# A change to a kernel

A Trainium2 kernel in Tile. Each change is traced through the code before it is run; then its result is given, and at the end why.

## The inputs

From the reference program:

~~~python
D_MODEL = 4096
BATCH = 1
SEQ = 256
DEPTH = 1
HEAD_DIM = 128
N_HEADS = D_MODEL // HEAD_DIM
N_HEADS_A = N_HEADS // 2
N_HEADS_B = N_HEADS - N_HEADS_A
D_A = N_HEADS_A * HEAD_DIM
D_B = N_HEADS_B * HEAD_DIM
D_MIX = D_A + D_B
DILATED_PATTERNS = ((128, 1), (512, 4), (2048, 16))
Q_BLOCK = 128
NSA_KV_HEADS = 2
NSA_GROUP = N_HEADS_B // NSA_KV_HEADS
D_KV_B = NSA_KV_HEADS * HEAD_DIM
CMP_BLOCK = 32
CMP_STRIDE = 16
CMP_HIDDEN = 2 * HEAD_DIM
SLC_BLOCK = 64
SLC_TOP = 16
SLC_LOCAL = 2
WIN_B = 512
NORM_EPS = 1e-6
kernel_name = 'hybrid_dilated_nsa_block'
_drawn_inputs = setup_inputs
def setup_inputs(seed: int = 0) -> dict:
    key = jax.random.key(seed)
    ks = jax.random.split(key, 14)
    d_in = sum(_in_widths())
    f = CMP_BLOCK * HEAD_DIM
    nrm = jax.random.normal
    return {
        'x': nrm(ks[0], (BATCH, SEQ, D_MODEL), jnp.float32),
        'norm_g': 1.0 + 0.02 * nrm(ks[1], (DEPTH, D_MODEL), jnp.float32),
        'w_in': nrm(ks[2], (DEPTH, D_MODEL, d_in), jnp.float32) * D_MODEL ** -0.5,
        'cmp_k_pe': 0.1 * nrm(ks[3], (DEPTH, CMP_BLOCK, HEAD_DIM), jnp.float32),
        'cmp_k_w1': nrm(ks[4], (DEPTH, f, CMP_HIDDEN), jnp.float32) * f ** -0.5,
        'cmp_k_w2': nrm(ks[5], (DEPTH, CMP_HIDDEN, HEAD_DIM), jnp.float32) * CMP_HIDDEN ** -0.5,
        'cmp_v_pe': 0.1 * nrm(ks[6], (DEPTH, CMP_BLOCK, HEAD_DIM), jnp.float32),
        'cmp_v_w1': nrm(ks[7], (DEPTH, f, CMP_HIDDEN), jnp.float32) * f ** -0.5,
        'cmp_v_w2': nrm(ks[8], (DEPTH, CMP_HIDDEN, HEAD_DIM), jnp.float32) * CMP_HIDDEN ** -0.5,
        'out_g_a': 1.0 + 0.02 * nrm(ks[9], (DEPTH, D_A), jnp.float32),
        'out_g_b': 1.0 + 0.02 * nrm(ks[10], (DEPTH, D_B), jnp.float32),
        'w_out': nrm(ks[11], (DEPTH, D_MIX, D_MODEL), jnp.float32) * D_MIX ** -0.5,
        'final_g': 1.0 + 0.02 * nrm(ks[12], (D_MODEL,), jnp.float32),
    }
def setup_inputs(seed=0):
    import zlib
    import numpy as np
    out = dict(_drawn_inputs(seed))
    spreads = {}
    factors = {'norm_g': 3.205,
     'cmp_k_pe': 8.0,
     'out_g_a': 30.867,
     'out_g_b': 32.096,
     'final_g': 8.297,
     'cmp_v_pe': 5.465}
    for name, (base, spread) in spreads.items():
        noise = np.random.default_rng([zlib.crc32(name.encode()), seed]).standard_normal(out[name].shape)
        drawn = base * np.exp(spread * noise) if base else spread * noise
        out[name] = jnp.asarray(drawn.astype(out[name].dtype))
    for name, factor in factors.items():
        out[name] = (out[name] * factor).astype(out[name].dtype)
    return out
~~~

## The kernel

This version passes the check below. Parts that the changes do not touch are left out, as marked.

~~~python
import math
from collections import deque
from contextlib import ExitStack
import numpy as np
import concourse.bass as bass
import concourse.tile as tile
from concourse import mybir
from concourse._compat import with_exitstack
F32 = mybir.dt.float32
F32R = mybir.dt.float32r
BF16 = mybir.dt.bfloat16
AF = mybir.ActivationFunctionType
OP = mybir.AluOpType
AX = mybir.AxisListType
P = 128
SEQ = 256
NT = SEQ // P
DM = 4096
KT = DM // P
HD = 128
NH = 16
DH = NH * HD
CW = 512
G4 = 4
NG = KT // G4
NCHUNK = 26
OUT_AT = [(i * CW, CW) for i in range(7)] + [(7 * CW, CW // 2), (7 * CW + CW // 2, CW // 2)]
W_KW = 22 * CW
W_GATE = 27 * CW
NGATE = 48
NC = 15
CST, CBL = 16, 32
Q = 32
HID = 256
EPS = 1e-6
WARM = 13
NKP = KT // 2
FAST = [1, 0, 1, 1, 0, 1, 1, 0, 1, 1, 0, 1, 0, 1, 0, 0]
FIRST = [0, 0, 1, 1, 0, 1, 1, 0, 1, 1, 0, 1, 0, 1, 0, 0]
SCALE = HD ** -0.5
BIG = 3.0e38
SLOPES = [float(np.exp2(np.float32(-8.0 * (h + 1) / NH))) for h in range(NH)]
SPAN = P + 2 * P
CP = 16
O_W, O_W0, O_C, O_S = 0, P, 2 * P, 2 * P + CP
N_B = O_S + 2 * P
N_B0 = 2 * P + CP
N_CONST = 2 * SPAN + N_B0 + N_B + P
def _constants():
    i = np.arange(P)[:, None]
    blocks = []
    for name in ("da", "mult"):
        for m in range(NT):
            d = (m * P + i) - np.arange((m + 1) * P)[None, :]
            c = ((d >= 0) & (d <= 128)) * 1.0
            c = c + ((d >= 0) & (d % 4 == 0)) + ((d >= 0) & (d % 16 == 0))
            blocks.append(np.where(c > 0, d, BIG) if name == "da" else c)
    keys = np.arange(P)
    ends = np.where(np.arange(CP) < NC, np.arange(CP) * CST + CBL - 1, 10 * SEQ)
    for m in range(NT):
        cols = [keys, ends, keys] if m == 0 else [P + keys, keys, ends, keys, P + keys]
        d = (m * P + i) - np.concatenate(cols)[None, :]
        blocks.append(np.where(d >= 0, d, BIG))
    blocks.append(np.eye(P))
    return np.concatenate(blocks, 1).astype(np.float32)
@with_exitstack
def hybrid_trunk(ctx: ExitStack, tc: tile.TileContext, a: dict):
    nc = tc.nc
    PS = bass.MemoryType.PSUM
    def opened(stack, name, bufs, **kw):
        return stack.enter_context(tc.tile_pool(name=name, bufs=bufs, reuse_waits="tile", **kw))
# ... lines 72 to 74 left out
    room = {}
    def mm3(out, lh, ll, rh, rl, start=True, stop=True):
        nc.tensor.matmul(out, lh, rh, start=start, stop=False)
        nc.tensor.matmul(out, lh, rl, start=False, stop=False)
        nc.tensor.matmul(out, ll, rh, start=False, stop=stop)
    def split_to(h, l, src, scale=None):
        if scale is None:
            nc.scalar.activation(h, src, AF.Copy)
            nc.vector.tensor_sub(l, src, h.bitcast(F32))
        else:
            nc.scalar.activation(h, src, AF.Copy, scale=scale)
            nc.vector.scalar_tensor_tensor(l, src, scale, h.bitcast(F32), op0=OP.mult, op1=OP.subtract)
    def rsqrt_mean(out, ss, width):
        t = room["work"].tile(list(out.shape), F32, name="rsq")
        nc.vector.tensor_scalar(t, ss, 1.0 / width, EPS, op0=OP.mult, op1=OP.add)
        nc.gpsimd.tensor_tensor(out, t, nhalf[:, : out.shape[1]], op=OP.pow)
    g_in = cst.tile([P, KT], F32, name="g_in")
    nhalf = cst.tile([P, 2], F32, name="nhalf")
    nc.vector.memset(nhalf, -0.5)
    ones = cst.tile([P, 1], F32, name="ones")
    nc.vector.memset(ones, 1.0)
    ident = cst.tile([P, P], F32, name="ident")
    g_out = cst.tile([P, KT], F32, name="g_out")
    K = {}
    QK = 8
    xh, xl = [], []
    x_raw = {}
    def load_xT(piece):
        q, half = divmod(piece, 2)
        if half == 0:
            xh.append(big.tile([P, QK, SEQ], F32R, name=f"xh{q}", tag="x", bufs=8))
            xl.append(big.tile([P, QK, SEQ], F32R, name=f"xl{q}", tag="x", bufs=8))
        t = x_raw[piece] = room["o"].tile([P, G4, SEQ], F32, name="xp", tag="o", bufs=8)
# ... lines 108 to 111 left out
                    nc.sync.dma_start(g_in, a["norm_g"])
        elif piece == 1:
            for j in range(0, G4, 2):
                nc.sync.dma_start(t[:, j : j + 2], a["xT"][piece, :, j : j + 2])
        else:
            nc.sync.dma_start(t, a["xT"][piece])
    def split_x(k):
        (q, i), (piece, j) = divmod(k, QK), divmod(k, G4)
        split_to(xh[q][:, i], xl[q][:, i], x_raw[piece][:, j], g_in[:, k : k + 1])
    x_nat = {}
    ssx = cst.tile([P, NT, 4], F32, name="ssx")
    def load_x_nat(i):
        m, q = divmod(i, 4)
        t = x_nat[i] = room["work"].tile([P, DM // 4], F32, name="xn", tag="xn", bufs=4)
        nc.sync.dma_start(t, a["x"][m * P : (m + 1) * P, q * DM // 4 : (q + 1) * DM // 4])
    def square_x(i):
        m, q = divmod(i, 4)
        t = x_nat.pop(i)
        nc.scalar.activation(t, t, AF.Square, accum_out=ssx[:, m, q : q + 1])
    rstd = cst.tile([P, NT], F32, name="rstd")
    def token_rms():
        s = room["work"].tile([P, NT], F32, name="ss")
        nc.vector.reduce_sum(s, ssx, axis=AX.X)
        rsqrt_mean(rstd, s, DM)
    sops = {}
    def add_blocks(s, a11, a12, a21, a22):
        nc.vector.scalar_tensor_tensor(s[:, 0], a21, -1.0, a22, op0=OP.mult, op1=OP.subtract)
        nc.vector.scalar_tensor_tensor(s[:, 1], s[:, 0], -1.0, a11, op0=OP.mult, op1=OP.subtract)
        nc.vector.tensor_tensor(s[:, 2], a11, a21, op=OP.subtract)
        nc.vector.tensor_tensor(s[:, 3], a12, s[:, 1], op=OP.subtract)
    minus_g = cst.tile([P, KT], F32, name="minus_g")
    def sum_blocks(i):
        if not FAST[i]:
            return
        k = 2 * i
        r1, r2 = x_raw[i // 2][:, k % G4], x_raw[i // 2][:, k % G4 + 1]
        a22 = room["work"].tile([P, P], F32, name="a22", tag="a22")
        nc.scalar.activation(a22, r2[:, P:], AF.Copy, scale=g_in[:, k + 1 : k + 2])
        s = sops[i] = room["work"].tile([P, 4, P], F32, name="st", tag="st")
        m1 = minus_g[:, k : k + 1]
        nc.vector.scalar_tensor_tensor(s[:, 0], r1[:, P:], m1, a22, op0=OP.mult, op1=OP.subtract)
        nc.vector.scalar_tensor_tensor(s[:, 1], r1[:, :P], m1, s[:, 0], op0=OP.mult, op1=OP.subtract)
        nc.vector.tensor_tensor(s[:, 2], a22, s[:, 1], op=OP.subtract)
        nc.vector.scalar_tensor_tensor(s[:, 3], r2[:, :P], g_in[:, k + 1 : k + 2], s[:, 1], op0=OP.mult, op1=OP.subtract)
    def split_sums(i):
        if FAST[i]:
            s = sops[i]
            t = room["sums"].tile([P, 2, 4, P], F32R, name=f"sum{i}")
            split_to(t[:, 0], t[:, 1], s)
            sops[i] = t
    def sums():
        nc.vector.tensor_scalar_mul(minus_g, g_in, -1.0)
        fast = [i for i in range(NKP) if FAST[i]]
        for n in range(len(fast) + 1):
            if n < len(fast):
                sum_blocks(fast[n])
            if n > 0:
                split_sums(fast[n - 1])
            yield
    tasks = deque()
    def advance():
        while tasks:
            t = tasks.popleft()
            try:
                next(t)
                tasks.appendleft(t)
                return
            except StopIteration:
                pass
    units = []
    chunks = []
    def add_chunk(srcs, width, lhs, done, before=None, pace=0.5):
        chunks.append((width, lhs, done, before, pace))
        n = KT // len(srcs)
        for g, src in enumerate(srcs):
            units.append((src, width, g * n, n, len(chunks) - 1))
    staged, splitted = {}, {}
    def stage_unit(u):
        src, width, k0, n, c = units[u]
        t = room["stage"].tile([P, n, width], F32, name="w", tag="w")
        if room["first"] and u == 0:
            for j, e in ((0, 1), (1, 2), (2, 4)):
                nc.scalar.dma_start(t[:, j:e], src[:, j:e])
        elif room["first"] and u < 4:
            for j in range(0, n, 2):
                nc.sync.dma_start(t[:, j : j + 2], src[:, j : j + 2])
        else:
            nc.sync.dma_start(t, src)
        staged[u] = t
    def split_unit(u, half):
# ... lines 202 to 204 left out
        h = room["split"].tile([P, n, width], F32R, name="wh", tag="wh")
        l = room["split"].tile([P, n, width], F32R, name="wl", tag="wl")
# ... lines 207 to 215 left out
    LOOK, LOOK_HELD = 2, 4
    def split_held(u, half, i):
        t = staged[u]
        n, width = 4, units[u][1]
        if i < 5:
            hl = room["held"].tile([P, 2, n, width], F32R, name="ehl", tag="ehl", bufs=5)
            h, l = hl[:, 0], hl[:, 1]
        else:
            h = room["split"].tile([P, n, width], F32R, name="eh", tag="wh")
            l = room["split"].tile([P, n, width], F32R, name="el", tag="wl")
        split_to(h, l, t[:, half * n : (half + 1) * n])
        splitted[u, half] = (h, l)
    hooks = {}
    def warm_up():
        idle = room["work"].tile([P, CW], BF16, name="idle", tag="st")
        nc.vector.memset(idle, 0.0)
        warm = room["psm"].tile([P, CW], F32, name="warm", tag="ps")
        for _ in range(WARM):
            nc.tensor.matmul(warm, idle[:, :P], idle, start=True, stop=True)
        first = room["work"].tile([P, 1], F32, name="first", bufs=1)
        nc.scalar.activation(first, ones, AF.Exp)
    def run_stream(begin=None, last=False, ordered=None):
        subs = [(u, s) for u in range(len(units)) for s in range(2)]
        n_st = n_sp = 0
        credit = 0.0
        ps = None
        first = room["first"]
        held_chunk = len(chunks) - 1 if last else None
        held = len(subs) - 8 if last else len(subs)
        for i, (u, s) in enumerate(subs):
            while True:
                if n_st < len(units) and n_st <= u + (2 if i else 0):
                    if first and n_st < 8:
                        load_xT(n_st)
# ... lines 250 to 256 left out
                    if first and n_st == 6:
                        early_loads()
                elif n_sp < len(subs) and n_sp <= i + (LOOK_HELD if n_sp >= held else LOOK) and subs[n_sp][0] < n_st:
                    if units[subs[n_sp][0]][4] == held_chunk:
                        if n_sp == len(subs) - 8:
                            open_held()
                        split_held(*subs[n_sp], n_sp - len(subs) + 8)
                    else:
                        split_unit(*subs[n_sp])
# ... lines 266 to 280 left out
            if k0 == 0 and s == 0:
                if before:
                    before()
                ps = [room["acc"].tile([P, CW], F32, name="acc", tag="acc") for _ in range(NT)]
            if c == held_chunk:
                wh, wl = splitted[u, s]
                for j in range(n):
                    h, l = lhs(k0 + n * s + j, 0)
                    mm3(ps[0][:, :width], h, l, wh[:, j], wl[:, j], start=(i == len(subs) - 8 and j == 0),
                        stop=(i == len(subs) - 1 and j == n - 1))
                for _ in range(2):
                    advance()
                continue
            wh, wl = splitted.pop((u, s))
            for j in range(n):
                k = k0 + n * s + j
                for m in range(NT):
                    h, l = lhs(k, m)
                    mm3(ps[m][:, :width], h, l, wh[:, j], wl[:, j], start=(k == 0), stop=(k == KT - 1))
                if k == KT - 1:
                    done(ps)
                if (c, k) in hooks:
                    hooks[c, k]()
                credit = min(credit + pace * width / CW, 2.0)
                while credit >= 1.0 and tasks:
                    credit -= 1.0
                    advance()
        if not last:
            return
        while tasks:
            advance()
        done(ps, 0)
        for i, (u, s) in enumerate(subs[-8:]):
            wh, wl = splitted.pop((u, s))
            k0, n = units[u][2:4]
            n //= 2
            for j in range(n):
                h, l = lhs(k0 + n * s + j, 1)
                mm3(ps[1][:, :width], h, l, wh[:, j], wl[:, j], start=(i == 0 and j == 0), stop=(i == 7 and j == n - 1))
        done(ps, 1)
    B12, B22, B11, B21 = range(4)
    T3, T1, T2, T4 = range(4)
    IN_PLACES, IN_BANKS = ("f0", "t", "w", "p", "f1"), ("p5", "p1", "p2", "p4", "p6", "p7", "p3", "e")
    OUT_PLACES, OUT_BANKS = ("f1", "t", "p", "f0", "w"), ("p7", "p1", "p6", "p5", "p4", "p2", "p3", "e")
    def run_pairs(w_src, dcs, lhs_of, sops, begin, places, names, out=False, later={}):
        fast, plain = [[i for i in range(NKP) if FAST[i] == f] for f in (1, 0)]
        plain.append(fast.pop())
        steps = [(0, (fast if f else plain).pop(0), f) for f in FIRST]
        steps += [(d, i, FAST[i]) for d in range(1, len(dcs)) for i in range(NKP)]
        N = len(steps)
        place, prev, used = [], [], {"f0": -3, "f1": -2, "p": -1}
        for n, (d, i, f) in enumerate(steps):
            x = "p" if not f and used["p"] <= n - 2 else min(("f0", "f1"), key=used.get)
            place.append(x)
            prev.append(used[x])
            used[x] = n
        LOADS = 3
        hl = {}
        for x in places:
            if x == "t":
                sums_b = room["pairs"].tile([P, 4, CW], F32, name="bt")
            elif x == "w":
                raw = [room["pairs"].tile([P, 4, CW], F32, name=f"bw{i}") for i in range(LOADS)]
            else:
                hl[x] = room["pairs"].tile([P, 2, 4 if x == "p" else 7, CW], F32R, name="b" + x)
        def load(n):
            if n < N:
                d, i, _ = steps[n]
                w, (g, half) = raw[n % LOADS], divmod(i, 2)
                ks = slice(2 * half, 2 * half + 2)
                c0, c1 = dcs[d][0]
                nc.sync.dma_start(w[:, B11 : B21 + 1], w_src[c0, g][:, ks])
                nc.sync.dma_start(w[:, B12 : B22 + 1], w_src[c1, g][:, ks])
        def split_blocks(n):
            w, t = raw[n % LOADS], sums_b
            h, l = hl[place[n]][:, 0], hl[place[n]][:, 1]
            if steps[n][2]:
                nc.scalar.activation(h[:, :3], w[:, B22:], AF.Copy)
                nc.vector.tensor_tensor(t[:, T3 : T1 + 1], w[:, B22 : B11 + 1],
                                        w[:, B12 : B12 + 1].to_broadcast([P, 2, CW]), op=OP.subtract)
                nc.scalar.activation(h[:, 3:5], t[:, T3 : T1 + 1], AF.Copy)
                nc.vector.tensor_add(t[:, T2], w[:, B22], t[:, T1])
                nc.vector.tensor_sub(t[:, T4], w[:, B21], t[:, T2])
                nc.scalar.activation(h[:, 5:], t[:, T2:], AF.Copy)
                nc.vector.tensor_sub(l[:, :3], w[:, B22:], h[:, :3].bitcast(F32))
                nc.vector.tensor_sub(l[:, 3:], t, h[:, 3:].bitcast(F32))
            else:
                split_to(h[:, :4], l[:, :4], w)
            load(n + LOADS)
        def block(i, row, col):
            return lhs_of(2 * i + col, row)
        def put_sums(d, ps, banks):
            dst = [scratch(dcs[d][1][c])[:, m] for c, m in ((0, 0), (1, 0), (0, 1), (1, 1))]
            for b in banks:
                t = room["parts"].tile([P, CW], F32, name="parts", tag="parts", bufs=8)
                nc.scalar.activation(t, ps[b], AF.Copy)
                for c in {"p1": (0, 1, 2, 3), "p5": (1, 3), "p6": (1, 2, 3), "p7": (2, 3),
                          "p2": (0,), "p3": (1,), "p4": (2,), "e": (3,)}[b]:
                    if b == "p1" and not out:
                        nc.gpsimd.dma_start(dst[c], t)
                    else:
                        nc.gpsimd.dma_start(dst[c], t, accum_op=OP.add)
        kept, resid = {}, {}
        def part():
            return room["parts"].tile([P, CW], F32, name="parts", tag="parts", bufs=8)
        def load_residual(d):
            for c, m in ((0, 0), (1, 0), (0, 1), (1, 1)):
                t = resid[f"c{m + 1}{c + 1}"] = part()
                c0 = dcs[d][0][c] * CW
                nc.gpsimd.dma_start(t, a["x"][m * P : (m + 1) * P, c0 : c0 + CW])
        def keep_first(ps):
            t = kept["c11"] = part()
            nc.scalar.activation(t, ps["p1"], AF.Copy)
            for x, y, bank in (("c12", "c11", "p6"), ("c21", "c12", "p7"), ("c22", "c21", "p5")):
                t = kept[x] = part()
                nc.vector.tensor_add(t, kept[y], ps[bank])
            nc.vector.tensor_add(kept["c12"], kept["c12"], ps["p5"])
            for x in resid:
                nc.vector.tensor_add(kept[x], kept[x], resid[x])
        def keep_rest(ps):
            for x, bank in (("c12", "p3"), ("c11", "p2"), ("c21", "p4"), ("c22", "e")):
                nc.vector.tensor_add(kept[x], kept[x], ps[bank])
            return kept
        split = 0
        def split_on(n):
            nonlocal split
            while split < N and split <= n + 3 and prev[split] <= n:
                split_blocks(split)
                split += 1
        for n in range(LOADS):
            load(n)
        for split in range(2):
            split_blocks(split)
        split = 2
        begin()
        split_on(-1)
        for n, (d, i, f) in enumerate(steps):
            if n % NKP == 0:
                ps = {b: room["banks"].tile([P, CW], F32, name=b) for b in names} if d == 0 else dict(ps)
                started = set()
            if out and d == len(dcs) - 1 and n % NKP == NKP // 2:
                load_residual(d)
            h, l = hl[place[n]][:, 0], hl[place[n]][:, 1]
            def product(bank, lhs, b, end=False):
                mm3(ps[bank], *lhs, h[:, b], l[:, b], start=bank not in started, stop=end)
                started.add(bank)
            if f:
                s = lambda j: (sops[i][:, 0, j], sops[i][:, 1, j])
                e = not any(k for _, _, k in steps[n + 1 : n - n % NKP + NKP])
                raws, sums = -B22, 3
                for bank, lhs, b in (
# ... lines 432 to 434 left out
                ):
                    product(bank, lhs, b, e and bank in ("p1", "p5", "p6", "p7"))
                if e and d == len(dcs) - 1:
                    keep_first(ps)
                elif e:
                    put_sums(d, ps, ("p1", "p7", "p5", "p6"))
            else:
                e = n % NKP == NKP - 1
                for bank, row, cols in (("p3", 0, (B12, B22)), ("p2", 0, (B11, B21)), ("p4", 1, (B11, B21)), ("e", 1, (B12, B22))):
                    for col, b in enumerate(cols):
                        product(bank, block(i, row, col), b, e and col == 1)
                if e and d == len(dcs) - 1:
                    return lambda: keep_rest(ps)
                if e:
                    put_sums(d, ps, ("p3", "p2", "p4", "e"))
# ... lines 450 to 452 left out
    def x_lhs(k, m):
        q, j = divmod(k, QK)
        return xh[q][:, j, m * P : (m + 1) * P], xl[q][:, j, m * P : (m + 1) * P]
    st = {}
    scr = {}
    def scratch(key, width=CW):
        if key not in scr:
            scr[key] = dram.tile([P, NT, width], F32, name=f"scr_{key}")
        return scr[key]
    def fetch(key, width=CW):
        t = room["zq"].tile([P, NT, width], F32, name="fetched", tag="qk", bufs=2)
        nc.sync.dma_start(t, scratch(key))
        return t
    def divide(t):
        for m in range(NT):
            nc.vector.tensor_scalar_mul(t[:, m], t[:, m], rstd[:, m : m + 1])
    def evict_away(key, width=CW):
        def done(ps):
            t = room["ev"].tile([P, NT, width], F32, name="away", tag="ev", bufs=3)
            for m in range(NT):
                nc.scalar.activation(t[:, m], ps[m][:, :width], AF.Copy, scale=rstd[:, m : m + 1])
            nc.sync.dma_start(scratch(key, width), t)
        return done
    def split_values(src):
        v = room["work"].tile([P, NT, 4, 2, HD], F32R, name="va", tag="n", bufs=2)
        for m in range(NT):
            split_to(v[:, m, :, 0], v[:, m, :, 1], src[:, m].rearrange("p (j d) -> p j d", j=4), rstd[:, m : m + 1])
        return v
    def transposed(src, key, scale=None):
        if key == "ka":
            hl = room["work"].tile([P, 2, 4, SEQ], F32R, name="kaT", tag="n", bufs=2)
            h, l = hl[:, 0], hl[:, 1]
        else:
            h = room["work"].tile([P, 4, SEQ], F32R, name=key + "Th", tag="qTh", bufs=1)
            l = room["work"].tile([P, 4, SEQ], F32R, name=key + "Tl", tag="qTl", bufs=1)
        for pair in range(2):
            pt = room["psm"].tile([P, 2, NT, P], F32, name="pt", tag="ps")
# ... lines 490 to 499 left out
    def o_tiles(which):
        if which not in o_sb:
            o_sb[which] = [room["o"].tile([P, NT, DH // 2], F32, name=f"o_{which}{q}", tag="o", bufs=4) for q in range(2)]
            o_sb["ss" + which] = cst.tile([P, NT, 4], F32, name="ss" + which)
        return o_sb[which]
    def o_at(which, c0, n):
        q, at = divmod(c0, DH // 2)
        return o_tiles(which)[q][:, :, at : at + n]
    def split_psum(pt, n, nm):
        h = room["work"].tile([P, CW], F32R, name=nm + "h", tag="pTh", bufs=2)
        l = room["work"].tile([P, CW], F32R, name=nm + "l", tag="pTl", bufs=2)
        split_to(h[:, :n], l[:, :n], pt[:, :n])
        return h, l
    def pipeline(units, stages, at):
        for t in range(len(units) + at[-1]):
            for f, d in reversed(list(zip(stages, at))):
                if 0 <= t - d < len(units):
                    f(units[t - d])
            yield
            yield
    def attend_a(hg):
        vsrc, qsrc = st.pop("va"), st.pop("qa")
        v = split_values(vsrc)
        ksrc = fetch(f"k{hg}")
# ... lines 524 to 537 left out
        o_tiles("a")
        parts = [slice(0, P), slice(P, SPAN)]
        live = {}
        def scores(j):
            s = room["psm"].tile([P, SPAN], F32, name="s", tag="ps")
            mm3(s[:, :P], qh[:, j, :P], ql[:, j, :P], kh[:, j, :P], kl[:, j, :P])
            mm3(s[:, P:], qh[:, j, P:], ql[:, j, P:], kh[:, j], kl[:, j])
            n = room["zq"].tile([P, SPAN], F32, name="n", tag="zt", bufs=4)
            nc.vector.scalar_tensor_tensor(n, K["DA"], SLOPES[hg * 4 + j], s, op0=OP.mult, op1=OP.subtract)
            mn = room["work"].tile([P, NT], F32, name="mn", tag="mn", bufs=4)
            den = room["work"].tile([P, NT], F32, name="den", tag="den", bufs=4)
            for m in range(NT):
                nc.vector.tensor_reduce(mn[:, m : m + 1], n[:, parts[m]], axis=AX.X, op=OP.min)
            for m in range(NT):
                nc.scalar.activation(n[:, parts[m]], n[:, parts[m]], AF.Exp, bias=mn[:, m : m + 1], scale=-1.0)
                nc.vector.scalar_tensor_tensor(n[:, parts[m]], n[:, parts[m]], 1.0, K["MULT"][:, parts[m]],
                                               op0=OP.mult, op1=OP.mult, accum_out=den[:, m : m + 1])
            rden = room["work"].tile([P, NT], F32, name="rden", tag="rden", bufs=4)
            nc.vector.reciprocal(rden, den)
            live[j] = (n, rden)
        def turn(j):
            n, rden = live[j]
            pt = room["psm"].tile([P, SPAN], F32, name="pt", tag="ps")
            for b in range(3):
                nc.tensor.transpose(pt[:, b * P : (b + 1) * P], n[:, b * P : (b + 1) * P], ident)
            live[j] = (*split_psum(pt, SPAN, "pa"), rden)
        def values(j):
            ph, pl, rden = live.pop(j)
            head = hg * 4 + j
            po = room["pso"].tile([P, NT, 2, HD], F32, name="po", tag="po")
# ... lines 568 to 573 left out
            t = room["work"].tile([P, NT, 2, HD], F32, name="ot", tag="c3", bufs=1)
# ... lines 575 to 579 left out
    def square_sums(which, hg):
        for m in range(NT):
            junk = room["zq"].tile([P, CW], F32, name="junk", tag="zt", bufs=4)
            nc.scalar.activation(junk, o_at(which, hg * CW, CW)[:, m], AF.Square,
                                 accum_out=o_sb["ss" + which][:, m, hg : hg + 1])
    def rms_of(which):
        s = room["work"].tile([P, NT], F32, name="so")
        nc.vector.reduce_sum(s, o_sb["ss" + which], axis=AX.X)
        r = cst.tile([P, NT], F32, name="ro" + which)
        rsqrt_mean(r, s, DH)
        o_sb["r" + which] = r
    yh, yl, turned = [None] * 4, [None] * 4, set()
    waiting, finished, gated = [("a", 0)], set(), set()
    def gate(which, i, sz):
        r = o_sb["r" + which]
        for m in range(NT):
            ys = o_at(which, i * CW, CW)[:, m]
            nc.vector.scalar_tensor_tensor(ys, ys, r[:, m : m + 1], sz[m], op0=OP.mult, op1=OP.mult)
        gated.add((which, i))
        yield
    def mixer_done(which):
# ... lines 601 to 605 left out
        def load():
            z = todo.pop(0)
            sz = [room["zq"].tile([P, CW], F32, name="sz", tag="zt", bufs=4) for m in range(NT)]
            for m in range(NT):
                nc.sync.dma_start(sz[m], scratch(f"z{z[0]}{z[1]}")[:, m])
            loaded.append((z, sz))
        load()
        if todo:
            load()
        for _ in range(3):
            yield
        while loaded:
            z, sz = loaded.popleft()
            for m in range(NT):
# ... lines 620 to 625 left out
    def gate_z(which, i):
        def done(ps):
            sz = [room["zq"].tile([P, CW], F32, name="sz", tag="zt", bufs=4) for m in range(NT)]
            last = which in finished and "b" in finished
            for m in range(NT):
                nc.scalar.activation(sz[m], ps[m], AF.Silu if last else AF.Copy, scale=rstd[:, m : m + 1])
            if last:
                tasks.appendleft(gate(which, i, sz))
            else:
                for m in range(NT):
                    nc.sync.dma_start(scratch(f"z{which}{i}")[:, m], sz[m])
                waiting.append((which, i))
        return done
    def turn_y(which, f0):
        q, j0 = divmod(f0 + (NH if which == "b" else 0), QK)
        if yh[q] is None:
            yh[q] = big.tile([P, QK, SEQ], F32R, name=f"yh{q}", tag="x", bufs=8)
            yl[q] = big.tile([P, QK, SEQ], F32R, name=f"yl{q}", tag="x", bufs=8)
        pt = room["psm"].tile([P, 2, NT, P], F32, name="pt", tag="ps")
        n = [o_at(which, (f0 + j) * P, P) for j in range(2)]
        for j in range(2):
            for m in range(NT):
                nc.tensor.transpose(pt[:, j, m], n[j][:, m], ident)
        k = q * QK + j0
        for j in range(2):
            nc.scalar.activation(n[j], pt[:, j], AF.Copy, scale=g_out[:, k + j : k + j + 1])
        n = o_at(which, f0 * P, 2 * P).rearrange("p m (j t) -> p j m t", j=2)
        h, l = [x[q][:, j0 : j0 + 2].rearrange("p j (m t) -> p j m t", m=NT) for x in (yh, yl)]
        split_to(h, l, n)
        turned.update((k, k + 1))
        yield
    y_sops = {}
    def sum_y(which, f0):
        i = (f0 + (NH if which == "b" else 0)) // 2
        if FAST[i]:
            n = o_at(which, f0 * P, 2 * P)
            s = room["res0"].tile([P, 4, P], F32, name="st", tag="st", bufs=2)
            add_blocks(s, n[:, 0, :P], n[:, 0, P:], n[:, 1, :P], n[:, 1, P:])
            yield
            t = y_sops[i] = room["sums"].tile([P, 2, 4, P], F32R, name=f"ysum{i}")
            split_to(t[:, 0], t[:, 1], s)
        yield
    B = {}
    def open_b():
        B["gates"] = room["work"].tile([P, NT, NGATE], F32, name="gates", bufs=1)
        B["kch"] = room["work"].tile([P, 2, CP], F32R, name="kch", bufs=1)
        B["kcl"] = room["work"].tile([P, 2, CP], F32R, name="kcl", bufs=1)
        B["vc3"] = room["work"].tile([3 * Q, 2, HD], F32R, name="vc3", bufs=1)
    w1, small = {}, {}
    def load_w1(i):
        if i < 8:
            w1[i] = room["o"].tile([P, 2 * 4, HID], F32, name="w1", tag="o", bufs=4)
            nc.sync.dma_start(w1[i], a[f"cmp_{'kv'[i // 4]}_w1"][i % 4])
    def load_small(which):
        pe = room["work"].tile([P, CBL], F32, name="pe", tag="pe", bufs=2)
        nc.sync.dma_start(pe, a[f"cmp_{'kv'[which]}_pe"])
        w2 = room["zq"].tile([P, 2, HD], F32, name="w2", tag="zt", bufs=4)
        nc.sync.dma_start(w2, a[f"cmp_{'kv'[which]}_w2"])
        small[which] = pe, w2
    def compress(t, which):
        tT = room["zq"].tile([P, 2, NT, P], F32, name="cT", tag="zt", bufs=4)
        pt = room["psm"].tile([P, 2, NT, P], F32, name="pt", tag="ps")
        for g in range(2):
            for m in range(NT):
                c0 = which * 2 * HD + g * HD
                nc.tensor.transpose(pt[:, g, m], t[:, m, c0 : c0 + HD], ident)
        nc.scalar.activation(tT, pt, AF.Copy)
        if which == 1:
            st["va"], st["qa"] = fetch("v0"), fetch("q0")
        pe, w2 = small.pop(which)
        w2h = room["work"].tile([P, 2, HD], F32R, name="w2h", tag="pTh", bufs=2)
        w2l = room["work"].tile([P, 2, HD], F32R, name="w2l", tag="pTl", bufs=2)
        yield
        bhl = room["o"].tile([P, CBL, 2, 2, NC], F32R, name="bhl", tag="o", bufs=4)
        bt = room["work"].tile([P, CBL, 2, NC], F32, name="bt", tag="qTh", bufs=1)
# ... lines 701 to 708 left out
        ph = room["pso"].tile([4 * NC, 2, HID], F32, name="ph", tag="po")
        ready = {}
        for grp in range(9):
            if grp < 8:
                w = room["work"].tile([P, 2, 4, HID], F32R, name="w1hl", tag="n", bufs=2)
# ... lines 714 to 720 left out
            if grp > 0:
                w = ready.pop(grp - 1)
                for j in range(4):
                    l = (grp - 1) * 4 + j
# ... lines 725 to 727 left out
        halves = room["work"].tile([4 * NC, HID], F32, name="halves", tag="pTh", bufs=2)
# ... lines 729 to 731 left out
        pt = room["psm"].tile([P, 2, 2, 2 * NC], F32, name="pt", tag="ps")
# ... lines 733 to 735 left out
        x = room["work"].tile([P, 2, 2 * NC], F32, name="gx", tag="gx", bufs=1)
        u = room["work"].tile([P, 2, 2 * NC], F32, name="gu", tag="gu", bufs=1)
# ... lines 738 to 745 left out
        hh = room["work"].tile([P, 2, 2 * NC], F32R, name="hh", tag="hh", bufs=1)
        hl = room["work"].tile([P, 2, 2 * NC], F32R, name="hl", tag="hl", bufs=1)
# ... lines 748 to 751 left out
        if which == 0:
            pk = room["psm"].tile([P, 2, NC], F32, name="pk", tag="ps")
# ... lines 754 to 756 left out
            kc = room["work"].tile([P, 2, CP], F32, name="kc", tag="kc", bufs=1)
# ... lines 758 to 760 left out
        else:
            for g in range(2):
                wide = room["zq"].tile([P, 2, 3, Q], F32, name="wide", tag="zt", bufs=4)
# ... lines 764 to 766 left out
                rh = room["work"].tile([P, 2, 3 * Q], F32R, name="rh", tag="pTh", bufs=2)
                rl = room["work"].tile([P, 2, 3 * Q], F32R, name="rl", tag="pTl", bufs=2)
                split_to(rh, rl, wide.rearrange("p f i c -> p f (i c)"))
                pv = room["psm"].tile([3 * Q, HD], F32, name="pv", tag="ps")
# ... lines 771 to 775 left out
    def start_b():
        for s in "hl":
            st["kT" + s] = room["kv"].tile([P, 2, N_B], F32R, name="kT" + s, tag="kT" + s)
        v = room["kv"].tile([P, 2, NT, 2, 2 * HD], F32R, name="vB", tag="v")
# ... lines 780 to 782 left out
        def put_k(br, t):
            pt = room["psm"].tile([P, 2, NT, P], F32, name="pt", tag="ps")
            for g in range(2):
                for m in range(NT):
                    nc.tensor.transpose(pt[:, g, m if br == 0 else 1 - m], t[:, m, g * HD : (g + 1) * HD], ident)
            at = O_S if br == 0 else O_W
            split_to(st["kTh"][:, :, at : at + SEQ], st["kTl"][:, :, at : at + SEQ],
                     pt.rearrange("p g m t -> p g (m t)"))
        def put_v(br, t):
            split_to(st["vBh"][:, :, br], st["vBl"][:, :, br], t)
        sel, kw = st.pop("sel"), st.pop("kw")
        put_k(1, kw)
        divide(sel)
# ... lines 796 to 808 left out
    def attend_b(hg):
        for _ in range(0 if hg else 3):
            yield
        qb = st.pop("qb")
        divide(qb)
        yield
# ... lines 815 to 827 left out
    def attend_half(hg, m):
# ... lines 829 to 835 left out
        n = room["work"].tile([P, 4, N_B + CP], F32, name="nb", tag="n", bufs=2)
# ... lines 837 to 840 left out
        den = room["work"].tile([P, 4, 2], F32, name="den", tag="den", bufs=4)
        live = {}
        def scores(j):
            for a0, a1 in cuts:
                s = room["psm"].tile([P, a1 - a0], F32, name="s", tag="ps")
                mm3(s, qh[:, j, ms], ql[:, j, ms], kh[:, g, a0:a1], kl[:, g, a0:a1])
                nc.vector.scalar_tensor_tensor(n[:, j, a0:a1], K["DB"][m][:, a0 - lo : a1 - lo], SLOPES[hg * 4 + j], s,
                                               op0=OP.mult, op1=OP.subtract)
            mn = room["work"].tile([P, 2], F32, name="mn", tag="mn", bufs=4)
            nc.vector.tensor_reduce(mn, both[:, j], axis=AX.X, op=OP.min)
            for i, sec in enumerate(sections):
                nc.scalar.activation(n[:, j, sec], n[:, j, sec], AF.Exp, bias=mn[:, 1 - i : 2 - i], scale=-1.0,
                                     accum_out=den[:, j, i : i + 1])
        def shares(j):
            nc.vector.reciprocal(den[:, j : j + 2], den[:, j : j + 2])
            nc.vector.tensor_mul(den[:, j : j + 2], den[:, j : j + 2], gt[:, j : j + 2, 1:3])
        def weigh(j):
            for i, sec in enumerate(sections):
                nc.vector.tensor_scalar_mul(n[:, j, sec], n[:, j, sec], den[:, j, i : i + 1])
        def compressed():
            c = n[:, :, O_C:O_S]
            mc = room["work"].tile([P, 4], F32, name="mc", tag="mc", bufs=2)
            dc = room["work"].tile([P, 4], F32, name="dc", tag="dc", bufs=2)
# ... lines 864 to 872 left out
            c3 = live["c"] = room["work"].tile([P, 4, 3, Q], F32, name="c3", tag="c3", bufs=1)
# ... lines 874 to 880 left out
        def turn(i):
            at, rows, _, vl = blocks[i]
            pt = room["psm"].tile([P, 4, P], F32, name="pt", tag="ps")
# ... lines 884 to 889 left out
            h = room["work"].tile([P, CW], F32R, name="pbh", tag="pTh", bufs=2)
# ... lines 891 to 895 left out
            else:
                l = room["work"].tile([P, CW], F32R, name="pbl", tag="pTl", bufs=2)
                split_to(h, l, flat)
                live["p", i] = (h, l)
        def values(i):
            if i == 0:
                live["o"] = room["pso"].tile([P, CW], F32, name="po", tag="po")
            _, _, vh, vl = blocks[i]
            ph, pl = live.pop(("p", i))
            if vl is None:
                nc.tensor.matmul(live["o"], vh, ph, start=False, stop=False)
            else:
                mm3(live["o"], vh, vl, ph, pl, start=i == 0, stop=i == len(blocks) - 1)
        for j in range(5):
            if j < 4:
# ... lines 911 to 918 left out
            yield
        for i in range(len(blocks) + 1):
            if i < len(blocks):
                turn(i)
            if i > 0:
                values(i - 1)
            yield
        oT = room["zq"].tile([P, 4, P], F32, name="oT", tag="zt", bufs=4)
        nc.scalar.activation(oT.rearrange("p j t -> p (j t)"), live["o"], AF.Copy)
        yield
        pt = room["psm"].tile([P, 4, P], F32, name="pt", tag="ps")
# ... lines 930 to 933 left out
        junk = room["zq"].tile([P, CW], F32, name="junk", tag="zt", bufs=4)
        nc.scalar.activation(junk, flat, AF.Square, accum_out=ss[:, m, hg : hg + 1])
        yield
    def y_lhs(k, m):
        while k not in turned:
            advance()
        q, j = divmod(k, QK)
        return yh[q][:, j, m * P : (m + 1) * P], yl[q][:, j, m * P : (m + 1) * P]
    res = {}
    NOUT = 9
    ssr = cst.tile([P, NT, NOUT], F32, name="ssr")
    def load_x(pool, i):
        c0, width = OUT_AT[i]
        xr = room[pool].tile([P, NT, width], F32, name="xr", tag="xr", bufs=1 if i == 0 else 2)
        nc.gpsimd.dma_start(xr, a["x"][:, c0 : c0 + width].rearrange("(m p) c -> p m c", p=P))
        return xr
    def load_gf(pool, width):
        gf = room[pool].tile([P, width], F32, name="gf", bufs=1)
        src = a["final_g"]
        nc.gpsimd.dma_start(gf, bass.AP(tensor=src.tensor, offset=src.offset, ap=[[0, P], [1, width]]))
        return gf
    def square_r(pool, r, m, i):
        junk = room[pool].tile([P, r.shape[-1]], F32, name="junk", tag="junk", bufs=1 if i == 0 else 2)
        nc.scalar.activation(junk, r, AF.Square, scale=DM ** -0.5, accum_out=ssr[:, m, i : i + 1])
    def res_at(i, m):
        c0, width = OUT_AT[i]
        q, at = divmod(c0, DM // 2)
        if (q, m) not in res:
            res[q, m] = room["o"].tile([P, DM // 2], F32, name=f"r{q}{m}", tag="o", bufs=4)
        return res[q, m][:, at : at + width]
    def first_chunk(xr, gf):
        for m in range(NT):
            r = xr[:, m]
            square_r("res0", r, m, 0)
            nc.vector.tensor_mul(r, r, gf)
        nc.gpsimd.dma_start(scratch("r0"), xr)
    def gf_at(i):
        c0, width = OUT_AT[i]
        return res["gf"][:, c0 : c0 + width]
    taken = set()
    def fetch_chunk(i):
        for m in range(NT):
            nc.gpsimd.dma_start(res_at(i, m), scratch(f"r{i}")[:, m])
        yield
    def take_chunk(i, kept=None):
        for m in range(NT):
            r = res_at(i, m)
            src = r if kept is None else kept[m]
            square_r("zq", src, m, i)
            nc.vector.tensor_mul(r, src, gf_at(i))
            taken.add((i, m))
            yield
    def out_chunk(i):
        def before():
            res["in", i] = load_x("zq", i)
        def done(ps, only=None):
            xr, gf = res["in", i], gf_at(i)
            for m in range(NT) if only is None else [only]:
# ... lines 992 to 996 left out
                else:
                    mean = room["work"].tile([P, 1], F32, name="mean")
# ... lines 999 to 1001 left out
                    finish(m, r, gf, mean)
        return before, done
    def finish(m, last, gf, mean):
        junk = room["zq"].tile([P, last.shape[-1]], F32, name="junk", tag="junk", bufs=2)
        ss = room["work"].tile([P, 1], F32, name="sr")
        nc.vector.scalar_tensor_tensor(junk, last, 1.0 / DM, last, op0=OP.mult, op1=OP.mult, accum_out=ss)
        t = room["work"].tile([P, 1], F32, name="rsq")
        nc.vector.tensor_add(t, ss, mean)
        r = cst.tile([P, 1], F32, name=f"rout{m}")
# ... lines 1011 to 1028 left out
    def w_chunk(col):
        return [a["w_in"][col, g] for g in range(NG)]
    def early_loads():
        nc.sync.dma_start(ident, a["consts"][:, N_CONST - P :])
        nc.sync.dma_start(g_out, a["out_g"])
    def next_stage():
        units.clear()
        chunks.clear()
        hooks.clear()
        staged.clear()
        splitted.clear()
    def banks(acc, psm, pso):
        stack = ExitStack()
        for name, n in (("acc", acc), ("psm", psm), ("pso", pso)):
            room[name] = opened(stack, name, n, space=PS)
        return stack
    right = ExitStack()
    room["ev"] = opened(right, "ev", 1, side="right")
# ... lines 1047 to 1050 left out
        room[name] = opened(inner, name, n)
    room["apart"].tile([P, 3 * HID], F32, name="apart")
# ... lines 1053 to 1055 left out
    add_chunk(w_chunk(20), CW, x_lhs, first_ps.extend, pace=0.4)
    add_chunk([a["w_kw"][g] for g in range(4)], 2 * HD, x_lhs, evict_away("kw", 2 * HD), pace=0.8)
    add_chunk([a["w_vg"][g] for g in range(8)], 2 * HD + NGATE, x_lhs, last_ps.extend, pace=0.8)
    hooks[0, 14] = lambda: tasks.append(sums())
    hooks[1, 26] = token_rms
    hooks[1, 28] = lambda: evict_away("kvc")(first_ps)
    run_stream()
    while tasks:
        advance()
    inner.close()
    room["pairs"] = opened(inner, "pairs", 1)
    def begin_pairs():
        evict_away("vg", 2 * HD + NGATE)(last_ps)
        psum.close()
        room["banks"] = opened(psum, "banks", 1, space=PS)
        right.close()
        room["parts"] = opened(right, "parts", 1, side="right")
    dcs = []
    for i in (0, 2):
        for n, c in (("q", 0), ("k", 4), ("v", 8)):
            dcs.append(((c + i, c + i + 1), (f"{n}{i}", f"{n}{i + 1}")))
        dcs.append(((16 + i, 17 + i), (f"qb{i}", f"qb{i + 1}")))
    dcs.append(((21, 12), ("sel", "za0")))
    ordered = ExitStack()
    ordered.enter_context(tc.manual_schedule())
    def put_residual(c):
        nc.gpsimd.dma_start(scratch(f"r{c}"), a["x"][:, c * CW : (c + 1) * CW].rearrange("(m p) c -> p m c", p=P))
# ... lines 1083 to 1090 left out
        room[name] = opened(mid, name, n)
    for name, n in (("zq", 2), ("work", 2)):
        room[name] = opened(top, name, n)
    def begin_rest():
# ... lines 1095 to 1102 left out
        cmat = room["work"].tile([P, N_CONST - P], F32, name="cmat", bufs=1)
# ... lines 1104 to 1106 left out
    def load_first():
        st["kvc"] = fetch("kvc")
        load_small(0)
        load_w1(0)
        load_w1(1)
    def attentions():
        t = st.pop("kvc")
        tasks.extend([compress(t, 0), compress(t, 1)] + [attend_a(hg) for hg in range(4)] + [mixer_done("a"), start_b()]
                     + [attend_b(hg) for hg in range(4)] + [mixer_done("b")])
# ... lines 1116 to 1119 left out
    for which, c, i in z_chunks:
        add_chunk(w_chunk(c + i), CW, x_lhs, gate_z(which, i), pace=1.5 if chunks else 1.1)
    n_in = len(chunks)
    hooks[n_in - 1, 8] = lambda: tasks.extend(turn_y("a", f) for f in range(0, 8, 2))
    hooks[n_in - 1, 16] = lambda: tasks.extend(turn_y("a", f) for f in range(8, 16, 2))
# ... lines 1125 to 1129 left out
    def before_out():
        while len(gated) < 8:
            advance()
        top.close()
        right.close()
        room["sums"] = opened(right, "ysums", 1, side="right")
        room["res0"] = opened(right2, "res0", 1, side="right")
        room["in0"] = load_x("res0", 0), load_gf("res0", CW)
    first_out = []
    add_chunk([a["w_out"][0, g] for g in range(NG)], CW, y_lhs, first_out.extend, before_out, pace=1.3)
    run_stream(begin_rest, ordered=ordered)
    while tasks:
        advance()
    mid.close()
    room["pairs"] = opened(inner, "pairs", 1)
    def begin_out():
        for m in range(NT):
            t = room["res0"].tile([P, CW], F32, name="st", tag="st", bufs=2)
            nc.scalar.activation(t, first_out[m], AF.Copy)
            first_out[m] = t
        psum.close()
        room["banks"] = opened(psum, "banks", 1, space=PS)
    def store_first():
        for m in range(NT):
            r = room["in0"][0][:, m]
            nc.vector.tensor_add(r, first_out[m], r)
        first_chunk(*room["in0"])
        right2.close()
        room["parts"] = opened(right2, "parts", 1, side="right")
    ordered.enter_context(tc.manual_schedule())
    rest = run_pairs(a["w_out"], dcs, y_lhs, y_sops, begin_out, OUT_PLACES, OUT_BANKS, out=True, later={9: store_first})
# ... lines 1161 to 1163 left out
        room[name] = opened(ctx, name, n)
    def begin_last():
        kept = rest()
        psum.close()
        room["acc"] = opened(ctx, "acc", 4, space=PS)
        res["gf"] = load_gf("zq", DM)
        tasks.extend([
            fetch_chunk(0), fetch_chunk(1), fetch_chunk(2), take_chunk(5, [kept["c11"], kept["c21"]]),
            take_chunk(6, [kept["c12"], kept["c22"]]), fetch_chunk(3), take_chunk(1), fetch_chunk(4),
            take_chunk(2), take_chunk(3), take_chunk(4),
        ])
    def open_held():
        while not {(5, 0), (5, 1), (6, 0), (6, 1)} <= taken:
            advance()
        right2.close()
        right.close()
        room["held"] = opened(ctx, "held", 1)
        room["work"] = opened(ctx, "work", 2)
    for i in (7, 8):
        before, done = out_chunk(i)
# ... lines 1184 to 1186 left out
def _tiles(w, n):
    return w.reshape(NG, G4, P, n, CW).transpose(3, 0, 2, 1, 4)
def kernel(x, norm_g, w_in, cmp_k_pe, cmp_k_w1, cmp_k_w2, cmp_v_pe, cmp_v_w1, cmp_v_w2,
           out_g_a, out_g_b, w_out, final_g):
# ... lines 1191 to 1215 left out
    for name, arr in arrays.items():
        arr = np.ascontiguousarray(arr)
        feeds[f"in_{name}"] = arr
        aps[name] = nc.dram_tensor(f"in_{name}", arr.shape, mybir.dt.from_np(arr.dtype), kind="ExternalInput").ap()
    aps["out"] = nc.dram_tensor("out", (SEQ, DM), F32, kind="ExternalOutput").ap()
    with tile.TileContext(nc) as tc:
        hybrid_trunk(tc, aps)
    r = run_bass_kernel_spmd(nc, [feeds], core_ids=[0])
    return r.results[0]["out"].reshape(1, SEQ, DM)
~~~

## The check

Each version is built for the chip and then run in the instruction-level simulator with its race detector on. The run must end, and the outputs must be finite and agree with the reference within bounds. A version can fail by a data race, a semaphore race, a deadlock, NaN or inf, wrong values, a read of memory that it has not written, or a refusal by the build. The simulator fills memory that was never written with NaN and refuses most reads of bytes that still belong to an earlier tile. Tile gives a tile its slot at its first write; tiles of one tag take their slots in the order in which the code first writes them, while other ready work may be reordered; a deadlock over slots is found when the kernel is built. The race detector takes semaphore waits and drains, with what follows from them, as order. Queue order serves between TensorE's matmuls and transposes, except in the row-tile case below; on another engine it does not order a compute instruction's write after an earlier compute instruction's read, whatever the distance. It also counts as data races, when nothing orders them, two engines on one PSUM bank and 32-partition quadrant, reads included; two matmuls from different row tiles of one tiling mode into one bank and quadrant; and two Pool instructions in which different Q7 cores both read or both write the same 16 partitions, the cores being counted from each operand's start partition. A wait on an engine's compute instruction covers its earlier compute instructions. Most reads of SBUF or PSUM bytes last written under another tensor's name are refused, padding included.

## Change 1, to the kernel above

~~~diff
--- before.py
+++ after.py
@@ -35,7 +35,8 @@
 EPS = 1e-6
 WARM = 13
 NKP = KT // 2
-FAST = [1, 0, 1, 1, 0, 1, 1, 0, 1, 1, 0, 1, 0, 1, 0, 0]
+FAST_IN = [1, 0, 1, 1, 0, 1, 1, 0, 1, 1, 0, 1, 1, 0, 1, 0]
+FAST_OUT = [1, 0, 1, 1, 0, 1, 1, 0, 1, 1, 0, 1, 0, 1, 0, 0]
 FIRST = [0, 0, 1, 1, 0, 1, 1, 0, 1, 1, 0, 1, 0, 1, 0, 0]
 SCALE = HD ** -0.5
 BIG = 3.0e38
@@ -141,7 +142,7 @@
         nc.vector.tensor_tensor(s[:, 3], a12, s[:, 1], op=OP.subtract)
     minus_g = cst.tile([P, KT], F32, name="minus_g")
     def sum_blocks(i):
-        if not FAST[i]:
+        if not FAST_IN[i]:
             return
         k = 2 * i
         r1, r2 = x_raw[i // 2][:, k % G4], x_raw[i // 2][:, k % G4 + 1]
@@ -154,14 +155,14 @@
         nc.vector.tensor_tensor(s[:, 2], a22, s[:, 1], op=OP.subtract)
         nc.vector.scalar_tensor_tensor(s[:, 3], r2[:, :P], g_in[:, k + 1 : k + 2], s[:, 1], op0=OP.mult, op1=OP.subtract)
     def split_sums(i):
-        if FAST[i]:
+        if FAST_IN[i]:
             s = sops[i]
             t = room["sums"].tile([P, 2, 4, P], F32R, name=f"sum{i}")
             split_to(t[:, 0], t[:, 1], s)
             sops[i] = t
     def sums():
         nc.vector.tensor_scalar_mul(minus_g, g_in, -1.0)
-        fast = [i for i in range(NKP) if FAST[i]]
+        fast = [i for i in range(NKP) if FAST_IN[i]]
         for n in range(len(fast) + 1):
             if n < len(fast):
                 sum_blocks(fast[n])
@@ -323,8 +324,10 @@
     IN_PLACES, IN_BANKS = ("f0", "t", "w", "p", "f1"), ("p5", "p1", "p2", "p4", "p6", "p7", "p3", "e")
     OUT_PLACES, OUT_BANKS = ("f1", "t", "p", "f0", "w"), ("p7", "p1", "p6", "p5", "p4", "p2", "p3", "e")
     def run_pairs(w_src, dcs, lhs_of, sops, begin, places, names, out=False, later={}):
+        FAST = FAST_OUT if out else FAST_IN
         fast, plain = [[i for i in range(NKP) if FAST[i] == f] for f in (1, 0)]
-        plain.append(fast.pop())
+        while len(fast) > sum(FIRST):
+            plain.append(fast.pop())
         steps = [(0, (fast if f else plain).pop(0), f) for f in FIRST]
         steps += [(d, i, FAST[i]) for d in range(1, len(dcs)) for i in range(NKP)]
         N = len(steps)
@@ -372,7 +375,7 @@
         def put_sums(d, ps, banks):
             dst = [scratch(dcs[d][1][c])[:, m] for c, m in ((0, 0), (1, 0), (0, 1), (1, 1))]
             for b in banks:
-                t = room["parts"].tile([P, CW], F32, name="parts", tag="parts", bufs=8)
+                t = room["parts"].tile([P, CW], F32, name="parts", tag="parts", bufs=8 if out else 6)
                 nc.scalar.activation(t, ps[b], AF.Copy)
                 for c in {"p1": (0, 1, 2, 3), "p5": (1, 3), "p6": (1, 2, 3), "p7": (2, 3),
                           "p2": (0,), "p3": (1,), "p4": (2,), "e": (3,)}[b]:
@@ -382,7 +385,7 @@
                         nc.gpsimd.dma_start(dst[c], t, accum_op=OP.add)
         kept, resid = {}, {}
         def part():
-            return room["parts"].tile([P, CW], F32, name="parts", tag="parts", bufs=8)
+            return room["parts"].tile([P, CW], F32, name="parts", tag="parts", bufs=8 if out else 6)
         def load_residual(d):
             for c, m in ((0, 0), (1, 0), (0, 1), (1, 1)):
                 t = resid[f"c{m + 1}{c + 1}"] = part()
@@ -657,7 +660,7 @@
     y_sops = {}
     def sum_y(which, f0):
         i = (f0 + (NH if which == "b" else 0)) // 2
-        if FAST[i]:
+        if FAST_OUT[i]:
             n = o_at(which, f0 * P, 2 * P)
             s = room["res0"].tile([P, 4, P], F32, name="st", tag="st", bufs=2)
             add_blocks(s, n[:, 0, :P], n[:, 0, P:], n[:, 1, :P], n[:, 1, P:])
~~~

### Trace

1. The hunks in order.
 - Constants: `FAST` becomes `FAST_IN` and `FAST_OUT`; `FIRST` is unchanged.
 - `sum_blocks`, `split_sums` and `sums` read `FAST_IN`. They touch tags `a22` and `st`, the `sum{i}` tiles and `x_raw`.
 - `run_pairs` binds a local `FAST` and pops in a loop, so `steps`, `place` and `prev` are rebuilt.
 - `put_sums` and `part` give tag `parts` 6 buffers on the input side and 8 on the output side.
 - `sum_y` reads `FAST_OUT`, which feeds the `ysum{i}` tiles.

2. Counts. `FAST_IN` has ones at 0, 2, 3, 5, 6, 8, 9, 11, 12, 14, which is ten. `FAST_OUT` equals the old list: 0, 2, 3, 5, 6, 8, 9, 11, 13, which is nine. `FIRST` has eight ones, at 2, 3, 5, 6, 8, 9, 11, 13.

3. Does `steps` for d = 0 still cover each pair once? On the input side `fast` drops 14 and then 12, leaving eight. `plain` is 1, 4, 7, 10, 13, 15, 14, 12, also eight. `FIRST` has eight zeros, so both lists drain exactly and neither `pop(0)` meets an empty list. On the output side one pop takes 13, as before. A pair that is fast elsewhere may run plain here, because that branch reads only `x_lhs` and `w`. `sum(FIRST)` reaches the builtin: the local that `run_pairs` binds is `sums`, a different name.

4. Are the group ends right for d ≥ 1? The last fast step is now position 14 and the last step is 15, plain since `FAST_IN[15]` is 0. `e = not any(...)` at 14 looks only at step 15, so `p1`, `p5`, `p6` and `p7` end at 14. `n % NKP == NKP - 1` ends `p2`, `p3`, `p4` and `e` at 15. At d = 0 the order follows `FIRST`: fast ends at 13, plain at 15. `started` is emptied at each d, so each bank begins with `start=True`. (Lines 432 to 434, the product list, are left out; they take i generically through `sops[i]` and `lhs_of`.)

5. Buffer rotation. Trips for n = 0 to 2: plain takes `f0` because `used["p"]` is -1 and not ≤ -2; plain takes `p`; fast takes `f1` with `prev` -2. These depend on `FIRST` alone and are unchanged. In a later d, position 12 is fast, 13 plain, 14 fast, 15 plain. Position 13 takes `p` if `p` was last used by position 11 or earlier; position 11 is fast, and 10 was the plain one, so it does. Position 15 does too, 13 being two back. The fast ones alternate `f0` and `f1`. `prev[split]` is always below `split`, so after step n the condition `prev[split] <= n` admits split n+1. No step reads a place before its split is issued. The fast path fills blocks 0 to 6 of the seven in `f0` and `f1`; `p`, four wide, is used only by plain steps.

6. Are `sops[12]` and `sops[14]` written before use? `sums` runs from `hooks[0, 14]`. Credit has reached its cap of 2.0 by then, so two advances come at once and one per 2.5 k after. The ninth, for i = 12, needs `x_raw[6]`, and the tenth, for i = 14, needs `x_raw[7]`. Seven more advances at pace 0.4 take about 17 k, past the end of chunk 0. Piece 7 is issued when `n_st` is 7, which `n_st <= u + 2` permits at u = 5, k = 20. Tag `o` has 8 slots for 8 pieces, so none is overwritten. The generator has eleven yields, the last splitting i = 14, and `while tasks: advance()` drains it before `inner.close()`.

7. Tags `a22` and `st` take two more tiles in the same write-then-split order: `split_sums(fast[n - 1])` follows `sum_blocks(fast[n])`, so at most two `st` tiles live at once, as for the earlier trips. The `sops[i]` entry is replaced only after `split_to` has read the old tile.

8. Space with `pairs` open. `sums` tiles are 2·4·128·4 = 4096 bytes each: 9 gave 36864, 10 give 40960. `parts` tiles are 2048 bytes: 8 gave 16384, 6 give 12288. `bt` 8192, three `bw` 24576, `f0` and `f1` 57344, `p` 16384 and x 65536 stay. The sum of these is 225280 before and after, so this phase does not grow.

9. Space in the first stream. Here `parts` is absent and `sums` grows by 4096. Printed sizes: x 65536, `xp` 32768, `ev` 12288, `xn` 16384, `apart` 3072, `sums` 40960; together 171008. The buffer counts of `stage`, `split` and `work` are in left-out lines. The look-aheads suggest three of each, 24576 + 24576, and `work` about 5 KiB more. That lands near 225 KB, close to the pairs phase that already fits. The total cannot be formed exactly, so this remains the open risk.

10. Do six `parts` slots deadlock? A `put_sums` call takes four. The fifth and sixth start the next call, and the seventh waits for the release of the first. That tile's readers are gpsimd DMAs waiting on its own ACT copy and on earlier accumulations into the same scratch, never on a later ACT copy, so each slot drains. In the last d, `keep_first` holds four (`c11`, `c12`, `c21`, `c22`), `resid` is empty on the input side, and nothing printed asks for a fifth afterwards. The output side holds four residuals and four kept, and keeps eight.

11. Ordering and banks. `put_sums` at 14 and 15 now sit close together. Each bank is its own tile, so the matmul of the next d into `p1` waits for the ACT copy out of it. The Trainium skill's PSUM page makes an engine pair on one bank and quadrant a collision; the tile dependency on `ps[b]` separates them. DRAM accumulates follow the plain `p1` store on the same scratch tile, tracked there; the DMA page requires a semaphore for that, which the framework inserts.

12. Values. Pairs 12 and 14 go through the same seven-product form from the same split operands, with fp32 rounding only. All 4 selection blocks of 64 keys fit within a top 16, so no discrete choice can flip.

13. `sum_y` with `FAST_OUT` fills exactly the keys the output `run_pairs` reads, since `out=True` picks `FAST_OUT`. No printed line still needs the global `FAST`.

14. Forecast: nothing found fails. The riskiest new access is the read of `sops[14]` in d = 1, closed by the `while tasks: advance()` before `inner.close()`. The remaining doubt is the extra 4096 bytes during the first stream, whose pool counts are partly unseen.

Verdict before the run: it passes the check (chance of passing: 80 in 100).

### Result

The version passed the check. It also gave the right result on a Trainium2 chip.

## Why change 1 passed

A near version deadlocked:

~~~text
DeadlockException: Deadlock detected!
Tile parts_12082 (needed by I-12083, InstTensorTensor from kernel.py::399) is waiting for a slot of tag 'parts' (without tag= or offset=, a tile's tag is its name) of pool 'parts' (bufs=6); all of that tag's slots are held by parts_11912, parts_11914, parts_11916, parts_11918, parts_12078, parts_12080.
Tile wh_12214 (needed by I-12216, InstActivation from kernel.py::83) is waiting for a slot of tag 'wh' (without tag= or offset=, a tile's tag is its name) of pool 'split' (bufs=3); all of that tag's slots are held by wh_12154, wh_12158, wh_12164.
[cut]
~~~

From that version to this one:

~~~diff
--- before.py
+++ after.py
@@ -376,5 +376,5 @@
             dst = [scratch(dcs[d][1][c])[:, m] for c, m in ((0, 0), (1, 0), (0, 1), (1, 1))]
             for b in banks:
-                t = room["parts"].tile([P, CW], F32, name="parts", tag="parts", bufs=6)
+                t = room["parts"].tile([P, CW], F32, name="parts", tag="parts", bufs=8 if out else 6)
                 nc.scalar.activation(t, ps[b], AF.Copy)
                 for c in {"p1": (0, 1, 2, 3), "p5": (1, 3), "p6": (1, 2, 3), "p7": (2, 3),
@@ -386,5 +386,5 @@
         kept, resid = {}, {}
         def part():
-            return room["parts"].tile([P, CW], F32, name="parts", tag="parts", bufs=6)
+            return room["parts"].tile([P, CW], F32, name="parts", tag="parts", bufs=8 if out else 6)
         def load_residual(d):
             for c, m in ((0, 0), (1, 0), (0, 1), (1, 1)):
~~~

The change shrinks `parts` on the input side to pay for a tenth `sum{i}` tile. The place most easily broken is the last output group. `load_residual(d)` calls `part()` four times for `resid`. `keep_first` then calls it four more times, for `c11`, `c12`, `c21` and `c22`, and only afterwards runs `kept[x], kept[x], resid[x]`, the residuals' last reader. Eight tiles of one tag are live together, and `bufs=8 if out else 6` supplies eight. The input side skips `load_residual` through the `out` test, so it keeps at most four, and six suffice.

The near version has plain `bufs=6` in both places. Its message lists all six slots: parts_11912 to parts_11918, likely the four residuals, and parts_12078 and parts_12080, likely `c11` and `c12`. parts_12082, needed by an InstTensorTensor, is likely `c21`. It cannot get a slot before residuals that are read after it are released. The wait of wh_12214 is likely a consequence.

The deciding rule, a held slot frees only after its tile's last access, comes from the message and the code, together with the order that `tc.manual_schedule()` fixes, which here keeps the residuals' reads behind the write of `c21`. The kernel before the change was protected by `bufs=8`.

The trace in hindsight. Step 10 decided it: four residuals and four kept tiles on the output side, eight slots there, four kept on the input side. Step 7 is false in its count: pairs 12 and 14 come in and pair 13 goes out, so the fast pairs rise from nine to ten and tags `a22` and `st` each take one more tile, not two; its argument about the order still holds. The other counts agree: ten and nine ones in the two lists, eight fast and eight plain steps at d = 0, eleven yields, 225280 bytes before and after, and 171008 bytes for the printed first-stream tiles. Step 9 rested on guessed buffer counts for `stage`, `split` and `work`, which are left out; the passing build settles that the space fits. Step 4 leaned on the left-out product list; the right result in the simulator and on the chip settles that doubt for these inputs.

To carry over. When a change lowers the `bufs` of a tag shared by several callers, count, for each mode of the code, the tiles held together until their last reader, as with four `resid` and four `kept` tiles here.
